# A change to a kernel

A Trainium2 kernel in raw Bass. Each change is traced through the code before it is run; then its result is given, and at the end why.

## The inputs

From the reference program:

~~~python
D_MODEL = 1024
BATCH = 1
SEQ = 256
DEPTH = 1
HEAD_DIM = 64
DILATED_GROUPS = ((128, 1), (512, 4), (2048, 16))
N_DIL = len(DILATED_GROUPS)
HEADS_PER_GROUP = 8
N_ATTN_HEADS = N_DIL * HEADS_PER_GROUP
ATTN_WIDTH = N_ATTN_HEADS * HEAD_DIM
ATTN_OUT_WIDTH = HEADS_PER_GROUP * HEAD_DIM
ATTN_BLOCK = 128
N_REL_BUCKETS = 32
REL_MAX_DISTANCE = 2048
D_INNER = 2 * D_MODEL
SSM_HEAD_DIM = 64
N_SSM_HEADS = D_INNER // SSM_HEAD_DIM
N_SSM_GROUPS = 4
HEADS_PER_SSM_GROUP = N_SSM_HEADS // N_SSM_GROUPS
D_STATE = 128
CONV_WIDTH = 4
SSD_CHUNK = 128
XBC_WIDTH = D_INNER + 2 * N_SSM_GROUPS * D_STATE
N_BRANCHES = 2
D_FF = -(-8 * D_MODEL // (3 * 256)) * 256
IN_PROJ_WIDTH = 3 * ATTN_WIDTH + D_INNER + XBC_WIDTH + N_SSM_HEADS + N_BRANCHES * D_MODEL
EPS = 1e-6
DEPTH_2 = 2
GRID_W = 64
CTX_LEN = 256
Q_BLOCK = 128
D_FF_2 = 2816
N_MOD = 9
ROPE_BASE = 10000.0
NEG = -1e30
A_HEADS = 8
A_KV_HEADS = 2
A_WINDOW = 128
B_HEADS = 4
B_V_DIM = 2 * HEAD_DIM
C_HEADS = 8
C_V = 64
def setup_inputs(seed=0):
    out = dict(first_inputs(seed))
    for name, value in second_inputs(seed + 1).items():
        if name != "x":
            out[name + "_2"] = value
    return out
def setup_inputs(seed=0):
    import zlib
    import numpy as np
    out = dict(_drawn_inputs(seed))
    spreads = {}
    factors = {'norm1_w': 3.155,
     'conv_b': 3.896,
     'ssm_norm_w': 5.359,
     'norm2_w': 4.305,
     'final_norm_w': 2.841,
     'a_q_norm_2': 8.0,
     'a_k_norm_2': 8.0,
     'a_sink_2': 8.0,
     'b_q_norm_2': 8.0,
     'b_k_norm_2': 8.0,
     'b_lambda_q1_2': 64.0,
     'b_lambda_k1_2': 64.0,
     'b_lambda_q2_2': 8.0,
     'b_lambda_k2_2': 8.0,
     'b_sub_norm_2': 6.444,
     'c_q_a_norm_2': 8.0,
     'c_kv_a_norm_2': 8.0,
     'c_w_uq_2': 3.077,
     'c_q_nope_norm_2': 8.0,
     'c_q_rope_norm_2': 8.0,
     'c_k_nope_norm_2': 8.0,
     'c_k_rope_norm_2': 8.0,
     'd_q_norm_2': 27.624,
     'd_k_norm_2': 30.631,
     'd_rpb_2': 41.036}
    for name, (base, spread) in spreads.items():
        noise = np.random.default_rng([zlib.crc32(name.encode()), seed]).standard_normal(out[name].shape)
        drawn = base * np.exp(spread * noise) if base else spread * noise
        out[name] = jnp.asarray(drawn.astype(out[name].dtype))
    for name, factor in factors.items():
        out[name] = (out[name] * factor).astype(out[name].dtype)
    return out
~~~

## The kernel

This version passes the check below. Parts that the changes do not touch are left out, as marked.

~~~python
from contextlib import ExitStack
import numpy as np
import concourse.bass as bass
from concourse import mybir
ALU = mybir.AluOpType
ACT = mybir.ActivationFunctionType
F32 = mybir.dt.float32
F32R = mybir.dt.float32r
AX = mybir.AxisListType
P = 128
S = 256
NT = S // P
D = 1024
KD = D // P
HD = 64
# ... lines 16 to 19 left out
NG = len(DILATIONS)
# ... lines 21 to 41 left out
SIDE = 4
WT = 512
TW = 256
MOD_BANK = 3
MOD_W = 2 * P
# ... lines 47 to 49 left out
ARENA = 26112
# ... lines 51 to 101 left out
    where, at = {}, 0
# ... lines 103 to 130 left out
def build(nc, W, consts, where, out):
    with ExitStack() as ctx:
        def sb(name, *free):
            return ctx.enter_context(nc.sbuf_tensor(name, [P, *free], F32))
        def sem(name):
            return ctx.enter_context(nc.semaphore(name))
# ... lines 137 to 144 left out
        arena = ctx.enter_context(nc.sbuf_tensor("arena", [P, ARENA], F32))
        def at(start, *free):
            n = int(np.prod(free))
            assert start + n <= ARENA
            names = " ".join("abc"[:len(free)])
            return arena[:, start:start + n] if len(free) == 1 else arena[:, start:start + n].rearrange(
                f"p ({names}) -> p {names}", **dict(zip("abc", free)))
# ... lines 152 to 157 left out
        resid = sb("resid", KD, 2 * S)
# ... lines 159 to 162 left out
        small = sb("small", 704)
        rstd = sb("rstd", 2 * S)
        squares = sb("squares", 2, 2 * S)
        cond = sb("cond", KD, 32)
        psum = ctx.enter_context(nc.psum_tensor("psum", [P, 8, 512], F32))
# ... lines 168 to 178 left out
        ident = C("ident")
# ... lines 180 to 199 left out
        te, ve, se, ge = nc.tensor, nc.vector, nc.scalar, nc.gpsimd
# ... lines 201 to 298 left out
        class LinearT(Stream):
# ... lines 300 to 322 left out
            def evac_scalar(self, act, step, i):
                b, part = divmod(i, self.per)
                if part == self.per - 1:
                    act.wait_ge(used, self.first + i + 1)
                    for n, t in enumerate(self.tiles):
                        g = b * len(self.tiles) + n
                        se.activation(self.dest[:, t, b * self.width:(b + 1) * self.width],
                                      psum[:, self.bank(g), 0:self.width], self.func).then_inc(evac_act, 1)
# ... lines 331 to 367 left out
        class Norm(Stage):
# ... lines 369 to 392 left out
            def scalar(self, act, step, i):
                if self.squares_at is not None:
                    for k in range(KD):
                        for event in self.have(k):
                            act.wait_ge(*event)
                        se.activation(self.squares_at[:, k, :], resid[:, k, self.a], ACT.Square).then_inc(norm_av, 1)
# ... lines 399 to 415 left out
            def vector(self, dve, step, i):
# ... lines 417 to 421 left out
                dest = resid if self.in_place else normed_raw
# ... lines 423 to 475 left out
        TOK, CTX, ALL = slice(0, S), slice(S, 2 * S), slice(0, 2 * S)
# ... lines 477 to 502 left out
        dta = small[:, 384:384 + NT * SH]
        a_exp = small[:, 448:448 + SH]
        dt_tmp = small[:, 512:512 + NT * SH]
        dt_raw = small[:, 576:576 + NT * SH].rearrange("p (t h) -> p t h", t=NT)
        la_t = squares[0:SH, 1, 0:S]
        group_rstd = rstd
        class Setup(Stage):
            def sync(self, sp, i):
                sp.dma_start(resid[:, :, TOK], W["x"]).then_inc(tokens_in, 16)
# ... lines 512 to 517 left out
                sp.dma_start(small[0:N_BUCKETS, 0:NG * HG], W["rel_bias"]).then_inc(rel_in, 16)
# ... lines 519 to 542 left out
        class Modulation(Stage):
# ... lines 544 to 547 left out
            def at(self, i):
                r, k = divmod(i, KD // 4 + 1)
                return self.first + r, 4 * k - 4
# ... lines 551 to 567 left out
            def tensor(self, pe, i):
# ... lines 569 to 572 left out
                elif k < 0:
                    pe.wait_ge(mod_rows, r)
                    for b in range(MOD_W // P):
                        last = te.transpose(psum[:, MOD_BANK, MOD_W + b * P:MOD_W + (b + 1) * P],
                                            mod_rows_sb[:, (r - 1) % 2, b * P:(b + 1) * P], ident)
# ... lines 578 to 598 left out
            def vector(self, dve, step, i):
                r, k = self.at(i)
                nb = MOD_W // P
                if k < 0 and i > 0:
# ... lines 603 to 605 left out
                    src = psum[:, MOD_BANK, MOD_W:2 * MOD_W].rearrange("p (b g s) -> p b g s", b=nb, g=4)[:, :, :, 0:2]
                    bias = col("b_mod", m, 4 * nb).rearrange("p (g b o) -> p b g o", b=nb, o=1)
                    ve.tensor_tensor(new, src, bias.to_broadcast([P, nb, 4, 2]), ALU.add).then_inc(mod_read, 1)
# ... lines 609 to 618 left out
        class RelRows(Stage):
# ... lines 620 to 625 left out
            def tensor(self, pe, i):
                pe.wait_ge(rel_in, 32)
                te.matmul(psum[0:NG * HG, SIDE, 0:TOEP], small[0:N_BUCKETS, 0:NG * HG],
# ... lines 629 to 671 left out
        class DtChain(Stage):
# ... lines 673 to 692 left out
            def vector(self, dve, step, i):
                if i == 0:
                    dve.wait_ge(*bank_free[self.stage.group + 1])
                    step(ve.tensor_tensor(dt_raw, dt_raw, row("dt_bias").rearrange("p (o h) -> p o h", o=1)
                                          .to_broadcast([P, NT, SH]), ALU.add))
# ... lines 698 to 703 left out
                    for t in range(NT):
# ... lines 705 to 712 left out
        class StateProducts(Stage):
            n = SG
            def tensor(self, pe, i):
# ... lines 716 to 718 left out
                for t in range(NT):
# ... lines 720 to 728 left out
        class TurnX(Stage):
            n = NT * KI // 4
            def tensor(self, pe, i):
# ... lines 732 to 737 left out
                for j in range(4):
                    last = te.transpose(psum[:, SIDE + i % 4, j * P:(j + 1) * P],
                                        conv[:, 4 * q + j, t * P:(t + 1) * P], ident)
# ... lines 741 to 752 left out
        class Scan(Stage):
            n = SH // 2 + 2
            def tensor(self, pe, i):
                if i < SH // 2:
# ... lines 757 to 761 left out
                    for j in range(2):
                        h = 2 * i + j
                        last = te.matmul(psum[:, SIDE + i % 2, j * S:(j + 1) * S],
                                         ident[0:SH, h:h + 1].to_broadcast([SH, P]), la_t, start=True, stop=True)
# ... lines 766 to 815 left out
        class Gating(Stage):
# ... lines 817 to 831 left out
            def scalar(self, act, step, i):
# ... lines 833 to 842 left out
                if i == SG:
                    load_tables()
                    for half in range(2):
                        act.wait_ge(gate_ms, half + 1)
                        r = (rstd[:], squares[:, 0, :])[half]
# ... lines 848 to 853 left out
            def vector(self, dve, step, i):
# ... lines 855 to 860 left out
                if i == SG:
                    for half in range(2):
                        dve.wait_ge(gate_sum, 2 * half + 2)
                        r = (rstd[:], squares[:, 0, :])[half]
                        ve.tensor_scalar(r, psum[:, SIDE + 2 + half, :], 1.0 / GW, EPS, ALU.mult, ALU.add
                                         ).then_inc(gate_ms, 1)
                if i > SG:
# ... lines 868 to 870 left out
                    r = (rstd[:], squares[:, 0, :])[g // 2][:, g % 2 * S:g % 2 * S + S]
# ... lines 872 to 905 left out
        class Attention1(Stage):
            n = NT * HG + 2
            def __init__(self):
                self.stat = small[:, 128:128 + 12].rearrange("p (b n) -> p b n", b=3)
            def tiles(self, u):
                return NG * (u // HG + 1)
            def tensor(self, pe, i):
                if i < NT * HG:
                    self.scores(pe, i)
                if 1 <= i <= NT * HG:
# ... lines 916 to 919 left out
                    for j in range(self.tiles(u)):
                        last = te.transpose(psum[:, SIDE + 2 + j // 4, j % 4 * P:(j % 4 + 1) * P],
                                            scores1[:, u % 2, j * P:(j + 1) * P], ident)
# ... lines 923 to 925 left out
            def scores(self, pe, u):
# ... lines 927 to 950 left out
            def scalar(self, act, step, i):
                if i < NT * HG:
                    act.wait_ge(a1_max, i + 1)
                    s, stat = scores1[:, i % 2, 0:self.tiles(i) * P], self.stat[:, i % 3, :]
                    se.activation(s, s, ACT.Exp, bias=stat[:, 0:1], scale=-1.0, accum_out=stat[:, 1:2]
                                  ).then_inc(a1_exp, 1)
                if 1 <= i <= NT * HG:
# ... lines 958 to 965 left out
            def vector(self, dve, step, i):
                if i < NT * HG:
                    t, h = divmod(i, HG)
                    w, stat = (t + 1) * P, self.stat[:, i % 3, :]
# ... lines 970 to 973 left out
                    src = psum[:, SIDE:SIDE + 2, :].rearrange("p b n -> p (b n)")[:, 0:NG * w]
                    ve.tensor_tensor_reduce(scores1[:, i % 2, 0:NG * w].rearrange("p (g n) -> p g n", g=NG),
                                            src.rearrange("p (g n) -> p g n", g=NG), bias, -1.0, 3e38,
                                            ALU.add, ALU.min, stat[:, 0:1]).then_inc(a1_max, 1)
                if i >= 2:
                    u = i - 2
                    t, h = divmod(u, HG)
                    total = self.stat[:, u % 3, 1:2]
# ... lines 982 to 986 left out
        class TurnAttention1(Stage):
            n = 2
            def tensor(self, pe, i):
                pe.wait_ge(a1_out, NT * HG)
                for m in range(2):
                    for t in range(NT):
                        last = te.transpose(psum[:, SIDE + i, m * S + t * P:m * S + (t + 1) * P],
                                            o_tok[:, t, i, m * P:(m + 1) * P], ident)
# ... lines 995 to 1005 left out
        class BranchGate(LinearF):
            def __init__(self, weights, dest, nth):
                super().__init__(weights, KD, KD, normed, TOK, dest)
                self.nth = nth
            def evac_scalar(self, act, step, i):
                super().evac_scalar(act, step, i)
                if i == self.n - 1:
                    act.wait_ge(*bank_free[self.group + KD - 1])
                    se.activation(self.dest, self.dest, ACT.Sigmoid).then_inc(gate_done, 1)
# ... lines 1015 to 1025 left out
        class AttnBranch(LinearF):
            def __init__(self):
                super().__init__(W["w_attn_branch"], 4, KD, attn1, TOK, None, evacs=["evac_dve"] * KD)
                self.x = [t[:, 0:4, CTX] for t in normed]
# ... lines 1030 to 1047 left out
        class LoadContext(Stage):
            def sync(self, sp, i):
                sp.wait_ge(merged_ready, KD)
                sp.wait_ge(mod_read, MOD_ROUNDS)
                sp.dma_start(resid[:, :, CTX], W["ctx"]).then_inc(ctx_in, 16)
        class Turn(Stage):
# ... lines 1054 to 1057 left out
            def tensor(self, pe, i):
                for n, tile in enumerate(self.tiles):
                    k = tile.shape[1]
                    last = te.transpose(psum[0:k, n // self.each, (n % self.each) * P:(n % self.each + 1) * P],
                                        tile, ident)
# ... lines 1063 to 1073 left out
        TT = 2 * NT
# ... lines 1075 to 1077 left out
        def beside(base, side, per=1):
            merged_steps, side = [], list(side)
            for j, step in enumerate(base):
                merged_steps.append(step)
                for _ in range(per):
                    if side and side[0][0] <= j:
                        merged_steps.append(side.pop(0)[1])
# ... lines 1085 to 1087 left out
        class HeadItem:
            def __init__(self, x, heads, width, needs, to=None, gain=None, turn=None):
                self.x, self.heads, self.width, self.needs = x, heads, width, needs
                self.to, self.gain, self.turn = to if to is not None else x, gain, turn
        class HeadNorms(Stage):
            def __init__(self, items, space):
                self.items, self.n = items, len(items) + 2
                self.base = take("heads", len(items))
                self.space = space
                self.stat = small[:, 576:576 + 24].rearrange("p (b n) -> p b n", b=3)
            def done(self, j):
                return hn_done, self.base + j + 1
            def slot(self, j):
                it, b = self.items[j], (self.base + j) % 3
                return (self.space[:, b, 0:it.heads * it.width].rearrange("p (h d) -> p h d", h=it.heads),
                        self.stat[:, b, 0:it.heads])
            def scalar(self, act, step, i):
                if i < len(self.items):
                    it = self.items[i]
                    act.wait_ge(*it.needs)
# ... lines 1108 to 1110 left out
                if 1 <= i <= len(self.items):
                    _, stat = self.slot(i - 1)
                    act.wait_ge(hn_ms, self.base + i)
                    step(se.activation(stat, stat, ACT.Ln))
                    se.activation(stat, stat, ACT.Exp, scale=-0.5).then_inc(hn_rstd, 1)
            def vector(self, dve, step, i):
                if i >= 2:
                    self.apply(dve, step, i - 2)
                if i < len(self.items):
                    sq, stat = self.slot(i)
                    dve.wait_ge(hn_sq, self.base + i + 1)
                    step(ve.tensor_reduce(stat, sq, AX.X, ALU.add))
                    ve.tensor_scalar(stat, stat, 1.0 / self.items[i].width, EPS, ALU.mult, ALU.add
                                     ).then_inc(hn_ms, 1)
            def apply(self, dve, step, j):
                it, (rot, stat) = self.items[j], self.slot(j)
                shape = [P, it.heads, it.width]
                dve.wait_ge(hn_rstd, self.base + j + 1)
                r = stat.rearrange("p (h o) -> p h o", o=1).to_broadcast(shape)
# ... lines 1130 to 1138 left out
                q = it.width // 4
                for axis in range(2):
                    for half in range(2):
                        a, b = (2 * axis + half) * q, (2 * axis + 1 - half) * q
                        s = sin[:, a:a + q].rearrange("p (o d) -> p o d", o=1).to_broadcast([P, it.heads, q])
# ... lines 1144 to 1149 left out
        class GainTables(Stage):
            def __init__(self, gains, cos, sin, width, tables):
                self.gains, self.cos, self.sin, self.width, self.tables = gains, cos, sin, width, tables
            def vector(self, dve, step, i):
                w, q = self.width, self.width // 4
                for gain, (gcos, gsin) in zip(self.gains, self.tables):
                    g = row(gain).rearrange("p (o d) -> p o d", o=1)
                    cos, sin = (C(t).rearrange("p (t d) -> p t d", t=NT) for t in (self.cos, self.sin))
                    ve.tensor_tensor(gcos, cos, g.to_broadcast([P, NT, w]), ALU.mult)
                    for axis in range(2):
                        for half in range(2):
                            a, b = (2 * axis + half) * q, (2 * axis + 1 - half) * q
                            ve.tensor_tensor(gsin[:, :, a:a + q], sin[:, :, a:a + q],
                                             g[:, :, b:b + q].to_broadcast([P, NT, q]), ALU.mult)
                ve.drain().then_inc(tables_ready, 1)
        tn_mm, tn_hi, tn_done = sem("turned_ready"), sem("turned_hi_copied"), sem("turned_copied")
        class TurnItem:
            def __init__(self, tiles, needs, out, scale=1.0, pair=False):
                self.tiles, self.needs, self.out, self.scale, self.pair = tiles, needs, out, scale, pair
        class Turns(Stage):
# ... lines 1170 to 1178 left out
            def tensor(self, pe, i):
                it = self.items[i]
                for event in it.needs:
# ... lines 1182 to 1184 left out
                for j, tile in enumerate(it.tiles):
                    last = te.transpose(psum[0:tile.shape[1], TURN_BANK, j * P:(j + 1) * P], tile, ident)
                last.then_inc(tn_mm, 1)
            def scalar(self, act, step, i):
# ... lines 1189 to 1191 left out
                src = self.psum(it)
                if len(out.shape) == 3:
                    src = src.rearrange("p (a n) -> p a n", a=out.shape[1])
                se.activation(out, src, ACT.Copy, scale=it.scale).then_inc(tn_hi if it.pair else tn_done, 1)
            def vector(self, dve, step, i):
                it = self.items[i]
                if it.pair:
                    dve.wait_ge(tn_hi, self.hi0 + sum(a.pair for a in self.items[:i]) + 1)
                    hi, lo = it.out
                    src = self.psum(it)
                    if len(lo.shape) == 3:
                        src = src.rearrange("p (a n) -> p a n", a=lo.shape[1])
                    ve.scalar_tensor_tensor(out=lo, in0=src, scalar=it.scale, in1=hi.bitcast(F32),
                                            op0=ALU.mult, op1=ALU.subtract).then_inc(tn_done, 1)
        aa_scores, aa_max, aa_exp, aa_probs, aa_turned, aa_copied, aa_copied2, aa_pv, aa_out = (
            sem("pair_" + n) for n in ("scores_ready", "max_ready", "exp_ready", "probs_ready", "probs_turned",
                                       "turned_copied", "second_turned_copied", "values_ready", "values_read"))
        class Pair:
            def __init__(self, maps, bias, values, out, needs=(), minus_sink=None, lam=None, rows=None):
                self.rows = rows
                self.maps, self.bias, self.values, self.out = maps, bias, values, out
                self.needs, self.minus_sink, self.lam = needs, minus_sink, lam
# ... lines 1214 to 1223 stand in the diff
                    if u.lam is not None:
                        joint += 1
                    else:
                        single += 1
                    u.probs = (aa_probs, joint) if u.lam is not None else (aa_exp, self.base + units.index(u) + 1)
                    u.second = (aa_copied2, single)
                    u.read = (aa_max if u.bias is not None else aa_exp, self.base + units.index(u) + 1)
                counts["joint"], counts["single"] = joint, single
            def tensor(self, pe, i):
                if i < len(self.units):
                    u = self.units[i]
                    for event in u.needs:
                        pe.wait_ge(*event)
                    if i >= 2:
                        pe.wait_ge(*self.units[i - 2].read)
# ... lines 1239 to 1243 left out
                            at0 += keys.shape[1]
                    if u.rows is not None:
                        turn, rows = u.rows
                        for n in range(2):
# ... lines 1248 to 1255 stand in the diff
                        pe.wait_ge(*self.units[j - 1].second)
# ... lines 1257 to 1266 stand in the diff
                        pe.wait_ge(aa_out, self.base + j)
                    at0 = 0
                    for n, values in enumerate(u.values):
                        for k, v in enumerate(values):
                            last = te.matmul(psum[:, 6, at0:at0 + v.shape[1]], self.turned[:, j % 2, n, k * P:(k + 1) * P],
                                             v, start=(k == 0), stop=(k == len(values) - 1))
                        at0 += values[0].shape[1]
# ... lines 1274 to 1290 stand in the diff
                    w = len(u.values[0]) * P
                    se.copy(self.turned[:, j % 2, 0, 0:w], psum[:, 4, 0:w]).then_inc(aa_copied, 1)
            def vector(self, dve, step, i):
                if i < len(self.units):
# ... lines 1295 to 1310 stand in the diff
                        src = psum[:, 6, at0:at0 + dest.shape[1]]
# ... lines 1312 to 1341 stand in the diff
                    return
                step(ve.reciprocal(stat[:, 2:4], stat[:, 2:4]))
                step(ve.tensor_tensor(stat[:, 3:4], stat[:, 3:4], u.lam, ALU.mult))
                step(ve.tensor_scalar(s[:, 1, 0:u.width], s[:, 1, 0:u.width], stat[:, 3:4], None, ALU.mult))
                ve.scalar_tensor_tensor(out=s[:, 0, 0:u.width], in0=s[:, 0, 0:u.width], scalar=stat[:, 2:3],
                                        in1=s[:, 1, 0:u.width], op0=ALU.mult, op1=ALU.subtract
                                        ).then_inc(aa_probs, 1)
        BK, BV, AK, AV, BQ, AQ = 0, 512, 1024, 1152, 1280, 1792
        ab = at(0, TT, 2304)
# ... lines 1351 to 1364 stand in the diff
        class Lambda(Stage):
            def scalar(self, act, step, i):
                load_tables()
                act.wait_ge(lam_dots, 1)
                se.activation(lam_tmp, lam_tmp, ACT.Exp).then_inc(lam_ready, 1)
            def vector(self, dve, step, i):
                ve.tensor_scalar(minus_sink.rearrange("p (h s) -> p s h", s=2),
                                 row("sink").rearrange("p (s h) -> p s h", s=2), -1.0, None, ALU.mult)
                for n, (a, b) in enumerate((("lq1", "lk1"), ("lq2", "lk2"))):
                    step(ve.tensor_tensor(lam_prod[:, n, :], row(a), row(b), ALU.mult))
                ve.tensor_reduce(lam_tmp, lam_prod, AX.X, ALU.add).then_inc(lam_dots, 1)
# ... lines 1376 to 1382 left out
        def heads_of(a, t, start, heads):
            return a[:, t, start:start + heads * HD].rearrange("p (h d) -> p h d", d=HD)
        def ab_pairs(t, needs):
            ctx_only = t >= NT
            keys = slice(S, 2 * S) if ctx_only else slice(0, 2 * S)
            key_tiles = range(NT, TT) if ctx_only else range(TT)
            mine, b_units, a_units = slice(t * P, (t + 1) * P), [], []
            for h in range(4):
                rows = [slice(0, HD), slice(HD, P)]
                b_units.append(Pair([(q2[a, h, mine], [k2[a, h, keys]]) for a in rows], None,
                                    [[ab[:, kt, BV + h * P:BV + (h + 1) * P] for kt in key_tiles]],
                                    [ab[:, t, BQ + h * P:BQ + (h + 1) * P]], lam=lam, needs=needs if h == 0 else ()))
                bias = no_mask if ctx_only else mask(t)
                a_units.append(Pair([(q2[a, 4 + h, mine], [k2[a, 4, keys]]) for a in rows], bias,
# ... lines 1397 to 1403 left out
        class SubNorm(Stage):
            n = 2
            def __init__(self, t, after):
# ... lines 1407 to 1409 left out
                self.r, self.fits, self.total, self.few = (
                    small[:, 600 + 16 * self.base + 4 * k:604 + 16 * self.base + 4 * k] for k in range(4))
            def scalar(self, act, step, i):
                if i == 0:
# ... lines 1414 to 1416 left out
                    se.activation(sub_sq, self.y, ACT.Square, scale=2.0 ** -20).then_inc(sub_squares, 1)
# ... lines 1418 to 1421 left out
            def vector(self, dve, step, i):
                largest = float(np.finfo(np.float32).max) * 2.0 ** -40
                y = self.y.rearrange("p (h d) -> p h d", h=4)
                if i == 0:
                    dve.wait_ge(sub_squares, self.base + 1)
                    step(ve.tensor_reduce(self.total, sub_sq.rearrange("p (h d) -> p h d", h=4), AX.X, ALU.add))
# ... lines 1428 to 1441 left out
        cq = at(0, NT, QR)
        ckr = at(1536, TT, KVR + ROPE)
        dq = at(2688, NT, 512)
        dk = at(3712, TT, 512)
        dv = at(5760, TT, 512)
        head_space_cd = at(7808, 3, QR)
        ckv_t = split_at("ckv_t", (10112, 11136), 2, 512)
        cq_t = split_at("cq_t", (12160, 13696), 6, S)
        dq_t = at(15232, 4, S)
# ... lines 1451 to 1457 stand in the diff
        turned_cd = at(10112, 2, 2, 512)
# ... lines 1459 to 1465 stand in the diff
        class SpreadKeys(Stage):
            def __init__(self, after):
                self.after = after
# ... lines 1469 to 1474 left out
        class GridLoad(Stage):
            n = NT * 4
# ... lines 1477 to 1488 left out
                                                  [[1, GRID_W], [RPB_PAD, ROWS], [1, GRID_W]])).then_inc(bias_in, 16)
        def grid_pairs(t, needs):
            mine, units = slice(t * P, (t + 1) * P), []
# ... lines 1492 to 1498 stand in the diff
        def mla_pairs(t, needs):
            mine, units = slice(t * P, (t + 1) * P), []
            for j in range(4):
# ... lines 1502 to 1508 stand in the diff
            def sync(self, sp, i):
                sp.wait_ge(stage_end, 3 * sum(meet for _, meet in segments))
                sp.dma_start(out[0].rearrange("(t p) n -> p t n", p=P), result).then_inc(out_done, 16)
# ... lines 1512 to 1527 left out
        mod_ring0 = [t[:, k:k + 4, CTX] for t in (resid, normed_raw, under_hi) for k in (0, 4)]
        mod_ring1 = [at(17408 + MOD_CHUNK * s, 4, MOD_W) for s in range(MOD_RING)]
        segments.append(([
# ... lines 1531 to 1534 left out
        segments.append(([
# ... lines 1536 to 1543 left out
        last_norm = Norm(TOK, lambda k, s: col("final", k), None, into=resid)
        segments.append(([
            ([attn_branch, mixer_out, norm2, *ffn0, last_norm], 0, 1),
            ([LoadContext()], 0.1, 0.2),
            ([Modulation(1, mod_ring1, (a1_max, NT * HG))], 0.1, 0.95),
        ], 0))
        def alone(*stages):
            segments.append(([([stage], 0, 1) for stage in [Merged(steps_of(*stages))]], 1))
# ... lines 1552 to 1571 left out
        ab_main = follows(norm, *[
            LinearT(W[name], KD, width, normed, tiles, ab[:, :, start:start + cols_n])
            for tiles, name, width, start, cols_n in (
# ... lines 1575 to 1589 left out
        heads = HeadNorms(head_items, head_space)
        def turn_two(start, m, tiles, need, dest, scale=1.0):
            return TurnItem([ab[:, t, start + (m + j) * P:start + (m + j + 1) * P] for j in range(2) for t in tiles],
                            [heads.done(need)], dest, scale)
        side_of = {x_t: TOK, ctx_t: CTX}
        turn_items = []
        for tiles, first_head in ((ctx_t, 0), (x_t, 4)):
            turn_items += [turn_two(BK, m, tiles, first_head + 1, k2[:, m:m + 2, side_of[tiles]]) for m in (0, 2)]
            turn_items += [TurnItem([ab[:, t, AK:AK + P] for t in tiles], [heads.done(first_head + 3)],
                                    k2[:, 4, side_of[tiles]])]
        for tiles, first_head in ((x_t, 8), (ctx_t, 12)):
            for start, need, m0 in ((BQ, first_head + 1, 0), (AQ, first_head + 3, 4)):
                turn_items += [turn_two(start, m, tiles, need, q2[:, m0 + m:m0 + m + 2, side_of[tiles]], HD ** -0.5)
                               for m in (0, 2)]
        turns = Turns(turn_items)
        h_steps, t_steps = steps_of(heads), steps_of(turns)
        side = [(10 + j, h_steps[j]) for j in range(4)]
        side += [(14, h_steps[4]), (15, h_steps[5])] + [(16, s) for s in t_steps[0:3]]
        side += [(20, h_steps[6]), (20, h_steps[7])]
        side += [(24, h_steps[8]), (24, h_steps[9])] + [(25, s) for s in t_steps[3:6]]
        side += [(28, h_steps[10]), (28, h_steps[11]), (30, h_steps[12]), (30, h_steps[13])]
        side += [(32, s) for s in t_steps[6:10]]
# ... lines 1612 to 1616 left out
        units = []
        for t in range(TT):
            units += ab_pairs(t, first_needs if t == 0 else [turns.done(13)] if t == NT else [])
        attend = Attend(units, s_ab, turned_ab)
        subs = [SubNorm(t, (aa_out, attend.base + 8 * t + 4)) for t in range(TT)]
        out_items = []
        for t in range(TT):
            for m in (4, 0):
                at0 = AQ if m == 0 else BQ
                need = (aa_out, attend.base + 8 * t + 8) if m == 0 else (sub_done, t + 1)
                out_items.append(TurnItem([ab[:, t, at0 + j * P:at0 + (j + 1) * P] for j in range(4)], [need],
# ... lines 1628 to 1631 left out
        side = [(3 + n, step) for n, step in enumerate(h_steps[14:18])]
        side += [(7 + n // 2, step) for n, step in enumerate(t_steps[10:14])]
# ... lines 1634 to 1636 left out
        alone(Merged(beside(steps_of(attend), side, per=2)))
# ... lines 1638 to 1647 left out
        cd_main = follows(norm, *[
            LinearT(W[name], KD, width, normed, tiles, dest)
            for tiles, name, width, dest in (
# ... lines 1651 to 1659 left out
        def whole(a, t, start, width):
            return a[:, t, start:start + width].rearrange("p (h d) -> p h d", h=1)
# ... lines 1662 to 1672 left out
        heads = HeadNorms(head_items, head_space_cd)
# ... lines 1674 to 1680 left out
        spread = SpreadKeys(heads.done(9))
        turn_items = [TurnItem([cq[:, t, m * P:(m + 1) * P] for t in x_t], [heads.done(1)],
                               [part[:, m, :] for part in cq_t], col("cq_norm", m), pair=True) for m in range(QR // P)]
        turn_items += [TurnItem([ckr[:, t, m * P:(m + 1) * P] for t in range(TT)], [heads.done(7)],
                                [part[:, m, :] for part in ckv_t], col("ckv_norm", m), pair=True) for m in range(KVR // P)]
        turn_items += [TurnItem([dq[:, t, (m + j) * P:(m + j + 1) * P] for j in range(2) for t in x_t], [heads.done(11)],
                                dq_t[:, m:m + 2, :], HD ** -0.5) for m in (0, 2)]
        turn_items += [TurnItem([dk[:, t, m * P:(m + 1) * P] for t in range(TT)], [heads.done(15)], dk_t[:, m, :])
                       for m in range(4)]
        turn_items += [TurnItem([mq[:, t, (h + j) * MQ:(h + j + 1) * MQ] for j in range(2) for t in x_t], [mla_heads.done(3)],
                                mq_t[0:MQ, h:h + 2, :], MQ ** -0.5) for h in range(0, 8, 2)]
        for tiles, dest, need in ((x_t, mk_x, 5), (ctx_t, mk_c, 7)):
            turn_items += [TurnItem([mk[:, t, (h + j) * MQ:(h + j + 1) * MQ] for j in range(2) for t in tiles],
                                    [mla_heads.done(need), (kr_spread, 1)], dest[0:MQ, h:h + 2, :]) for h in range(0, 8, 2)]
        first_needs = [bank_free[-1 - n] for n in range(BANKS)] + [(bias_in, grid_load.landed)]
        base = counts["turns"]
        units = grid_pairs(0, first_needs + [(tn_done, base + 14)]) + grid_pairs(1, [])
# ... lines 1698 to 1704 stand in the diff
        u_kv_x.ready = lambda k: turns.done(6 + k)
        h_steps, t_steps = steps_of(heads), steps_of(turns)
        side = [(j, h_steps[n]) for n, j in enumerate((6, 7, 10, 10, 11, 11))]
        side += [(12, t_steps[0]), (12, t_steps[1]), (13, t_steps[2]), (13, t_steps[3])]
        side += [(14, h_steps[6]), (14, h_steps[7]), (14, t_steps[4]), (15, h_steps[8]), (15, h_steps[9]), (15, t_steps[5])]
        side += [(18, h_steps[10]), (18, h_steps[11]), (19, t_steps[6]), (20, t_steps[7])]
        side += [(22, h_steps[12]), (22, h_steps[13]), (24, t_steps[8]), (24, t_steps[9])]
        side += [(26, h_steps[14]), (26, h_steps[15]), (27, h_steps[16]), (27, h_steps[17])]
        side += [(28 + n, t_steps[10 + n]) for n in range(4)]
        m_steps = steps_of(mla_heads)
        side += [(36 + n, m_steps[n]) for n in range(4)] + [(40, m_steps[4]), (40, m_steps[5])]
        side += [(41, (spread, 0)), (41, m_steps[6]), (42, t_steps[14]), (42, t_steps[15]), (42, m_steps[7])]
        base_steps = beside(steps_of(*cd_main[1:]), [(2 * n, step) for n, step in enumerate(steps_of(grid_load))])
        places = [n for n, (stage, _) in enumerate(base_steps) if stage is not grid_load]
        side = [(places[j], step) for j, step in side]
        alone(norm, Merged(beside(base_steps, side, per=2)))
        segments[-1] = (segments[-1][0], 0)
        side = [(0, m_steps[8]), (0, m_steps[9]), (0, t_steps[16]), (1, t_steps[17])]
        side += [(1 + n // 2, t_steps[18 + n]) for n in range(8)]
        side += [(7, t_steps[26]), (11, t_steps[27]), (15, t_steps[28]), (18, t_steps[29])]
        alone(Merged(beside(steps_of(attend), side, per=4)))
        segments[-1] = (segments[-1][0], 0)
        chain = [IntoResid(W["w_cd_out"], KD, normed, TOK, (1, 5))]
        chain[0].ready = lambda k: turns.done(29)
        norm = modulated(1, 6, 7, TOK)
        alone(*chain, norm, *ffn(W["w_gu21"], W["w_down21"], KF, TOK, hidden_x, (1, 8), norm))
        alone(Turn([resid[:, k, t * P:(t + 1) * P] for t in range(NT) for k in range(KD)],
                   lambda b: se.copy(result[:, b // 2, (b % 2) * 512:(b % 2 + 1) * 512], psum[:, b, :])))
        segments.append(([([Store()], 0, 1)], 0))
        plan, met = [], 0
        for tracks, meet in segments:
            met += meet
            plan.append((woven(tracks), met if meet else 0))
# ... lines 1738 to 1770 left out
def t_tiles(w, width, each=None):
    k, m = w.shape
    each = each or min(k // P, SLOT // width)
    a = w.reshape(k // (each * P), each, P, m // width, width)
    return a.transpose(3, 0, 2, 1, 4).reshape(-1, P, each * width)
# ... lines 1776 to 1846 left out
~~~

## The check

Each version is built for the chip and then run in the instruction-level simulator with its race detector on. The run must end, and the outputs must be finite and agree with the reference within bounds. A version can fail by a data race, a semaphore race, a deadlock, NaN or inf, wrong values, a read of memory that it has not written, or a refusal by the build. The simulator fills memory that was never written with NaN and refuses most reads of bytes that still belong to an earlier tile.

## Change 1, to the kernel above

~~~diff
--- before.py
+++ after.py
@@ -1214,10 +1214,10 @@
                 self.width = sum(keys.shape[1] for keys in maps[0][1])
         class Attend(Stage):
             def __init__(self, units, s, turned):
-                self.units, self.n = units, len(units) + 3
+                self.units, self.n = units, len(units) + 4
                 self.s, self.turned = s, turned
                 self.base = take("pairs", len(units))
-                self.stat = small[:, 128:128 + 16].rearrange("p (b n) -> p b n", b=4)
+                self.stat = small[:, 128:128 + 20].rearrange("p (b n) -> p b n", b=5)
                 self.joint0 = take("joint", 0)
                 joint, single = take("joint", 0), take("single", 0)
                 for u in units:
@@ -1248,8 +1248,8 @@
                             last = te.matmul(psum[:, 2 * (i % 2) + n, 0:rows[n].shape[1]], turn, rows[n],
                                              start=False, stop=True)
                     last.then_inc(aa_scores, 1)
-                if 2 <= i < len(self.units) + 2:
-                    j, u = i - 2, self.units[i - 2]
+                if 3 <= i < len(self.units) + 3:
+                    j, u = i - 3, self.units[i - 3]
                     pe.wait_ge(*u.probs)
                     if j >= 1:
                         pe.wait_ge(aa_copied, self.base + j)
@@ -1257,10 +1257,10 @@
                     for n in range(len(u.values)):
                         for k in range(len(u.values[n])):
                             last = te.transpose(psum[:, 4 + n, k * P:(k + 1) * P],
-                                                self.s[:, j % 3, n, k * P:(k + 1) * P], ident)
+                                                self.s[j % 4][:, n, k * P:(k + 1) * P], ident)
                     last.then_inc(aa_turned, 1)
-                if i >= 3:
-                    j, u = i - 3, self.units[i - 3]
+                if i >= 4:
+                    j, u = i - 4, self.units[i - 4]
                     pe.wait_ge(aa_copied, self.base + j + 1)
                     pe.wait_ge(*u.second)
                     if j >= 1:
@@ -1274,17 +1274,17 @@
                     last.then_inc(aa_pv, 1)
             def scalar(self, act, step, i):
                 if i < len(self.units):
-                    u, stat = self.units[i], self.stat[:, i % 4, :]
+                    u, stat = self.units[i], self.stat[:, i % 5, :]
                     act.wait_ge(aa_max, self.base + i + 1)
                     w = u.width + (u.minus_sink is not None)
                     for n in range(2):
-                        s = self.s[:, i % 3, n, 0:w]
+                        s = self.s[i % 4][:, n, 0:w]
                         src, scale = (s, -1.0) if u.bias is not None else (psum[:, 2 * (i % 2) + n, 0:w], 1.0)
                         last = se.activation(s, src, ACT.Exp, bias=stat[:, n:n + 1], scale=scale,
                                              accum_out=stat[:, 2 + n:3 + n])
                     last.then_inc(aa_exp, 1)
-                if 2 <= i < len(self.units) + 2:
-                    j, u = i - 2, self.units[i - 2]
+                if 3 <= i < len(self.units) + 3:
+                    j, u = i - 3, self.units[i - 3]
                     act.wait_ge(aa_turned, self.base + j + 1)
                     if j >= 2:
                         act.wait_ge(aa_pv, self.base + j - 1)
@@ -1295,16 +1295,16 @@
                     self.maxima(dve, i)
                 if 1 <= i <= len(self.units):
                     self.weights(dve, step, i - 1)
-                if 2 <= i < len(self.units) + 2:
-                    j, u = i - 2, self.units[i - 2]
+                if 3 <= i < len(self.units) + 3:
+                    j, u = i - 3, self.units[i - 3]
                     if len(u.values) == 2:
                         dve.wait_ge(aa_turned, self.base + j + 1)
                         if j >= 2:
                             dve.wait_ge(aa_pv, self.base + j - 1)
                         w = len(u.values[1]) * P
                         ve.tensor_copy(self.turned[:, j % 2, 1, 0:w], psum[:, 5, 0:w]).then_inc(aa_copied2, 1)
-                if i >= 3:
-                    j, u = i - 3, self.units[i - 3]
+                if i >= 4:
+                    j, u = i - 4, self.units[i - 4]
                     dve.wait_ge(aa_pv, self.base + j + 1)
                     at0 = 0
                     for n, dest in enumerate(u.out):
@@ -1312,30 +1312,30 @@
                         if u.lam is not None:
                             last = ve.tensor_copy(dest, src)
                         else:
-                            last = ve.tensor_scalar(dest, src, self.stat[:, j % 4, 2 + n:3 + n], None, ALU.mult)
+                            last = ve.tensor_scalar(dest, src, self.stat[:, j % 5, 2 + n:3 + n], None, ALU.mult)
                         at0 += dest.shape[1]
                     last.then_inc(aa_out, 1)
             def maxima(self, dve, i):
-                u, stat = self.units[i], self.stat[:, i % 4, :]
+                u, stat = self.units[i], self.stat[:, i % 5, :]
                 dve.wait_ge(aa_scores, self.base + i + 1)
-                if i >= 3:
-                    dve.wait_ge(aa_turned, self.base + i - 2)
+                if i >= 4:
+                    dve.wait_ge(aa_turned, self.base + i - 3)
                 if u.bias is None:
                     ve.tensor_reduce(stat[:, 0:2], psum[:, 2 * (i % 2):2 * (i % 2) + 2, 0:u.width], AX.X, ALU.max,
                                      negate=True).then_inc(aa_max, 1)
                     return
                 if u.minus_sink is not None:
-                    ve.tensor_copy(self.s[:, i % 3, :, u.width:u.width + 1],
+                    ve.tensor_copy(self.s[i % 4][:, :, u.width:u.width + 1],
                                    u.minus_sink.rearrange("p (n o) -> p n o", o=1))
                 for n in range(2):
                     first = 3e38 if u.minus_sink is None else u.minus_sink[:, n:n + 1]
-                    s, scores = self.s[:, i % 3, n, 0:u.width], psum[:, 2 * (i % 2) + n, 0:u.width]
+                    s, scores = self.s[i % 4][:, n, 0:u.width], psum[:, 2 * (i % 2) + n, 0:u.width]
                     if len(u.bias.shape) == 3:
                         s, scores = (a.rearrange("p (m k) -> p m k", k=S) for a in (s, scores))
                     last = ve.tensor_tensor_reduce(s, scores, u.bias, -1.0, first, ALU.add, ALU.min, stat[:, n:n + 1])
                 last.then_inc(aa_max, 1)
             def weights(self, dve, step, i):
-                u, stat, s = self.units[i], self.stat[:, i % 4, :], self.s[:, i % 3]
+                u, stat, s = self.units[i], self.stat[:, i % 5, :], self.s[i % 4][:]
                 dve.wait_ge(aa_exp, self.base + i + 1)
                 if u.lam is None:
                     step(ve.reciprocal(stat[:, 2:4], stat[:, 2:4]))
@@ -1351,14 +1351,14 @@
         q2 = at(9216, 8, 512)
         k2 = at(13312, 5, 512)
         head_space = at(15872, 3, 512)
-        s_ab = at(17408, 3, 2, 516)
-        turned_ab = at(20504, 2, 2, 512)
-        turn_tables = at(22552, 8, NT, HD)
-        sub_sq = at(23576, 512)
+        s_ab = [at(17408 + 1032 * n, 2, 516) for n in range(4)]
+        turned_ab = at(21536, 2, 2, 512)
+        turn_tables = at(23584, 8, NT, HD)
+        sub_sq = at(24608, 512)
         lam = small[:, 104:105]
         lam_tmp = small[:, 106:108]
         minus_sink = small[:, 108:116]
-        lam_prod = arena[:, 23576:23576 + 2 * HD].rearrange("p (n d) -> p n d", n=2)
+        lam_prod = arena[:, 24608:24608 + 2 * HD].rearrange("p (n d) -> p n d", n=2)
         rope64, rope32 = ("cos64", "sin64"), ("cos32", "sin32")
         tables64 = {g: (turn_tables[:, 2 * n], turn_tables[:, 2 * n + 1]) for n, g in enumerate(("aq", "ak", "bq", "bk"))}
         lam_dots, lam_ready = sem("lambda_dots_ready"), sem("lambda_exp_ready")
@@ -1451,7 +1451,7 @@
         dk_t = at(16256, 4, 512)
         grid_rows = at(18304, 8, NT, S)
         tables32 = {g: [at(22528 + 128 * n + 64 * m, NT, ROPE) for m in range(2)] for n, g in enumerate(("cqr", "ckr"))}
-        s_cd = at(22784, 3, 2, 512)
+        s_cd = [squares, *(at(22784 + 1024 * n, 2, 512) for n in range(3))]
         kr = at(25856, TT, ROPE)
         mq = at(0, NT, 8 * MQ)
         kv = at(1536, TT, 1024)
@@ -1459,7 +1459,10 @@
         mk = at(12160, TT, 8 * MQ)
         mq_t = normed_raw[:, :, CTX]
         mk_x, mk_c = under_hi[:, :, CTX], at(7808, 8, S)
-        o_grid, o_mla = squares, at(0, NT, 512)
+        o_grid = resid[:, 0:4, CTX].rearrange("p (t k) n -> p t k n", t=NT)
+        o_mla = resid[:, 4:8, CTX].rearrange("p (t k) n -> p t k n", t=NT)
+        def two_heads(o, t, j):
+            return o[:, t, j // 2, j % 2 * P:(j % 2 + 1) * P]
         def head_parts(a, t, pitch, start, width):
             return a[:, t, :].rearrange("p (h d) -> p h d", d=pitch)[:, :, start:start + width]
         kr_spread = sem("rotated_keys_spread")
@@ -1492,7 +1495,7 @@
             for j in range(4):
                 units.append(Pair([(dq_t[a, j, mine], [dk_t[a, j, :]]) for a in (slice(0, HD), slice(HD, P))], mask(2),
                                   [[dv[:, kt, h * HD:(h + 1) * HD] for kt in range(TT)] for h in (2 * j, 2 * j + 1)],
-                                  [o_grid[:, t, h * HD:(h + 1) * HD] for h in (2 * j, 2 * j + 1)],
+                                  [two_heads(o_grid, t, j)[:, n * HD:(n + 1) * HD] for n in range(2)],
                                   needs=needs if j == 0 else (),
                                   rows=(C("mirror64"), [grid_rows[:, h, t, :] for h in (2 * j, 2 * j + 1)])))
             return units
@@ -1502,7 +1505,7 @@
                 heads = (2 * j, 2 * j + 1)
                 units.append(Pair([(mq_t[0:MQ, h, mine], [mk_x[0:MQ, h, :], mk_c[0:MQ, h, :]]) for h in heads], None,
                                   [[kv[:, kt, h * P + HD:(h + 1) * P] for kt in range(TT)] for h in heads],
-                                  [o_mla[:, t, h * HD:(h + 1) * HD] for h in heads], needs=needs if j == 0 else ()))
+                                  [two_heads(o_mla, t, j)[:, n * HD:(n + 1) * HD] for n in range(2)], needs=needs if j == 0 else ()))
             return units
         result = at(0, NT, D)
         class Store(Stage):
@@ -1698,7 +1701,7 @@
         units += mla_pairs(0, [(tn_done, base + 26)]) + mla_pairs(1, [])
         attend = Attend(units, s_cd, turned_cd)
         for o, m, t, unit in ((o_grid, 4, 0, 4), (o_grid, 4, 1, 8), (o_mla, 0, 0, 12), (o_mla, 0, 1, 16)):
-            turn_items.append(TurnItem([o[:, t, j * P:(j + 1) * P] for j in range(4)], [(aa_out, attend.base + unit)],
+            turn_items.append(TurnItem([two_heads(o, t, j) for j in range(4)], [(aa_out, attend.base + unit)],
                                        [n[:, m:m + 4, t * P:(t + 1) * P] for n in normed], pair=True))
         turns = Turns(turn_items)
         u_q.ready = lambda k: turns.done(k)
~~~

### Trace

1. The diff, in order.
- `Attend.__init__`: `n` goes from len+3 to len+4. `stat` goes from 4 slots to 5, `small[:, 128:148]`.
- `tensor`: transposes move to `j = i - 3` and read `self.s[j % 4]`. Value matmuls move to `j = i - 4`. PSUM banks 4, 5 and 6 are touched.
- `scalar`: exp uses `s[i % 4]` and `stat[i % 5]`. The copy to `turned` moves to `i - 3`.
- `vector`: the second copy moves to `i - 3` and the output to `i - 4`. `maxima` waits `aa_turned` at `base + i - 3`.
- AB arena: `s_ab` becomes a list of four, and `turned_ab`, `turn_tables`, `sub_sq` and `lam_prod` move up.
- CD: `s_cd` is `squares` plus three arena pieces. `o_grid` and `o_mla` move to `resid[:, :, CTX]`, read through `two_heads`.
- `grid_pairs`, `mla_pairs` and the last four turn items use `two_heads`.

2. AB space, in fp32 words. `s_ab` covers 17408 to 17408 + 4*1032 = 21536. `turned_ab` takes 2048, to 23584. `turn_tables` takes 8*2*64 = 1024, to 24608. `sub_sq` takes 512, to 25120. `ARENA = 26112`, so 992 words (3968 bytes) per partition remain. The printed AB buffers do not overlap, apart from `lam_prod` inside `sub_sq`, the same aliasing as before. Width 516 holds the sink column at 512.

3. CD space. The three arena pieces run from 22784 to 25856, and `kr` starts at 25856. `tables32` ends at 22528 + 256 = 22784. `squares` is declared `[P, 2, 512]`, matching the other slots, and no CD unit has a sink, so width 512 suffices.

4. Score slots. Does `maxima(4)` overwrite slot 0 too soon? It waits `aa_turned >= base + 1`, the increment of unit 0's transposes. `maxima(9)` waits base + 6, which covers unit 5, the last user of slot 1. For units without bias the exp writes the slot, and it waits `aa_max`, raised after that same Vector wait. This closes.

5. Stat slots. `maxima(5)` reuses slot 0. Unit 0's output reads it at Vector step 4, before step 5, and the five slots cover the new lag of four. Exp(5) waits `aa_max`. Whether a left-out line uses `small[:, 144:148]` cannot be seen.

6. `turned` and PSUM. Copy j waits `aa_pv >= base + j - 1`, so unit j-2 has released `turned[j % 2]`. Transposes of j wait for the copies of j-1 out of banks 4 and 5. Value matmuls of j wait `aa_out >= base + j` before rewriting bank 6. All three waits count units rather than steps, so the shifted lag leaves them right.

7. Can Attend by itself cycle? At step 10 the tensor queue issues scores 10 (needs the read of unit 8), transposes 7 (needs its probabilities, made by step 8) and values 6 (needs copies made in step 9). Vector step 10 needs scores 10, turned 6, exp 9, turned 7 and values 6. None of these comes from a later step. Attend alone runs through.

8. Does `squares` as a score slot meet the norm? The first Vector write to it follows `aa_scores` from the tensor queue, where the CD norm's own work came earlier. The next norm, on TOK, follows `IntoResid`, whose readiness is `turns.done(29)`, behind all outputs. No conflict is visible.

9. Output shape. `resid[:, 0:4, CTX]` is [128, 4, 256], split to [128, 2, 2, 256]. `two_heads(o, t, 3)` is `o[:, t, 1, 128:256]`, 128 columns, and its halves are 64 wide, as the pair's value matmuls deliver. Each turn item reads the four tiles of one t, all written by that group's four pairs. After the CD norm the printed code works on the residual of TOK only, so the CTX half looks free.

10. The side schedule of the CD attention was not changed, although the lag was:
`side += [(7, t_steps[26]), (11, t_steps[27]), (15, t_steps[28]), (18, t_steps[29])]`
There are 8 grid and 8 MLA units, so 16. `n` was 19 (steps 0 to 18) and is now 20 (steps 0 to 19). `beside` appends base step j, then any side entries with place `<= j`.
The turn items number 6 + 2 + 2 + 4 + 4 + 8 = 26 before the final four, so items 26 to 29 need `aa_out` at base + 4, 8, 12 and 16.
Output of unit j is now issued at step j + 4:
- Item 26 needs unit 3, step 7. It is placed after step 7 and closes.
- Item 27 needs unit 7, step 11. It is placed after step 11 and closes.
- Item 28 needs unit 11, step 15. It is placed after step 15 and closes.
- Item 29 needs unit 15, step 19. It is placed after step 18, before step 19.

11. Could item 29 slip behind step 19 through the `per=4` limit? Four entries go after step 0, (0, ...) three times and (0, `t_steps[17]`) only if its place allowed it. Its place is 1, so three go after step 0. After step 1 there are `t_steps[17]` to `t_steps[19]`, three more, and then two per step. No backlog forms, and item 29 lands exactly after step 18.

12. Does the turn wait on the tensor queue? `Turns.tensor` takes `it = self.items[i]` with no lag and iterates `for event in it.needs`. The wait call itself is on a left-out line, but the need is `(aa_out, attend.base + 16)` and the transposes read `o_mla`, so the wait comes before them. The tensor queue then stands at `aa_out >= base + 16`.
The last increment is the output of unit 15, in Vector step 19, after `dve.wait_ge(aa_pv, self.base + 15 + 1)`. That `aa_pv` increment comes from the value matmul under `if i >= 4` with i = 19, which sits behind the waiting transpose on the same tensor queue.
So the tensor queue waits for Vector, and Vector waits for a matmul that the tensor queue has not reached. In the old form unit 15 was finished at i = 18, before the item, so the place 18 was exactly enough.

13. The AB attention has the same kind of placement for its output turns, and `SubNorm` has its own. Those lines are left out, so whether one of them hangs earlier cannot be settled. It would be the same kind of fault.

14. Ranking. The buffers, slots and waits inside Attend close. The cycle in step 12 needs no particular timing: queue order alone forces it on every schedule. The unseen `small[:, 144:148]` is only a possibility. The forecast is a hang at the last output turn of the CD attention, or earlier in AB if its places were equally tight.

Verdict before the run: it deadlocks (chance of passing: 4 in 100).

### Result

The version deadlocked.

~~~text
DeadlockException: Deadlock detected!
simulate(): machine quiescent with 23 timeline(s) still parked — deadlock:
  core 0 I-1352: parked on SemWait { wait: SyncWait { sync_type: semaphore, id: 108, ant_name: Some("weights_used"), wait_mode: sem_ge_imm, wait_value: Some(474), wait_reg: None }, receive_overhead_ns: 0 }
  core 0 I-15651: parked on SemWait { wait: SyncWait { sync_type: semaphore, id: 203, ant_name: Some("pair_values_read"), wait_mode: sem_ge_imm, wait_value: Some(48), wait_reg: None }, receive_overhead_ns: 12 }
  core 0 I-20413: parked on SemWait { wait: SyncWait { sync_type: semaphore, id: 192, ant_name: Some("turned_ready"), wait_mode: sem_ge_imm, wait_value: Some(52), wait_reg: None }, receive_overhead_ns: 8 }
[cut]
~~~

## Trying a fix

Step 12 found it. `pair_values_read` at 48 is `aa_out` at `attend.base + 16`: the AB attention took 32 pairs, so the base is 32. `turned_ready` at 52 is the last of 22 + 30 turn items, `t_steps[29]`, placed at 18.

~~~diff
--- before.py
+++ after.py
@@ -1725,5 +1725,5 @@
         side = [(0, m_steps[8]), (0, m_steps[9]), (0, t_steps[16]), (1, t_steps[17])]
         side += [(1 + n // 2, t_steps[18 + n]) for n in range(8)]
-        side += [(7, t_steps[26]), (11, t_steps[27]), (15, t_steps[28]), (18, t_steps[29])]
+        side += [(7, t_steps[26]), (11, t_steps[27]), (15, t_steps[28]), (19, t_steps[29])]
         alone(Merged(beside(steps_of(attend), side, per=4)))
         segments[-1] = (segments[-1][0], 0)
~~~

With place 19 the item follows the last value matmul on the tensor queue and the last output on Vector, so its wait can be met. Places 7, 11 and 15 already match the lag of four. The AB waits end at 32, and the run got past them. No space total changes. What remains is a race or wrong value that the hang hid, in `squares` as a score slot, the CTX half of `resid`, or `small[:, 144:148]`; none is visible. Chance of passing: 88 in 100.

The patched version passed the check.

The run confirms that place 19 ends the hang and that no race or wrong value stood behind it; the patched version was not run on a chip. The patch cures the fault and keeps the longer lag, the fourth score slot and the fifth stat slot. It gives up only the place of the last turn before the last Attend step. Places 7, 11 and 15 needed no mending.

## Why change 1 failed

The rule comes from the code: a wait must not precede, on one in-order queue, the work on which its increment depends. Before the change, unit 15's value matmul and output stood in Attend step 18, so a turn placed after that step was safe with nothing to spare. The hang page of the Trainium skill names unsatisfiable semaphore waits as a cause of hangs, so a chip would likely hang too (not run).

The trace in hindsight. The forecast was right. Step 12 decided it. Its account of Vector leaves out one wait: item 29 has `pair=True`, so its Vector part, also placed before step 19, likely stops first at `tn_hi`, which depends on the same missing transpose. The deadlock is the same. Step 10 had found the unchanged place 18 against the needed 19.

Step 11 is false where it says "Four entries go after step 0": three have place 0, and `t_steps[17]` has place 1. The step lists the three itself and its conclusion stands.

Step 13, resting on left-out lines, asked whether AB hangs earlier. The message places the stop at the last CD turn, and the patched version leaves AB as it is. Its pass also settles the open doubts about `small[:, 144:148]`, `squares` and the CTX half of `resid`, as far as the check goes.

To carry over. When a software pipeline gains a stage of lag, recompute every hand-placed side step that waits on its outputs, the last one above all: on each in-order queue its wait must come after all the work on that queue on which the awaited increment depends.
